# Hybrid transformer block: state-space, softmax and stick-breaking attention, convolution, feed-forward

A Trainium2 kernel in raw Bass, and a series of changes to it. Each change is traced through the code, then its result is given.

The kernel streams weight slots through `RAW` into the split pairs `WH` and `WL`, and `product` adds three matmuls per tile to recover precision; engines are ordered by explicit semaphores. The softmax attention runs `n = NT * FOX_HEADS`, which is 32 steps, one per head and block of 128 queries. In a step the tensor engine puts logits in PSUM bank `4 + i % 2`, VectorE finds the maximum, ScalarE writes `Exp` into one of four `TT` slots, and VectorE scales that slot in place by the reciprocal of the sum. Two iterations later `turn` transposes the slot into bank 6, `p_turned` copies it to `PT`, and after four steps `values` multiplies `PT` with `VTOK_F` into bank 7 for `output` to copy. The counts `lg_ready`, `nm_ready`, `p_exp`, `pn_ready`, `tr_ready`, `pt_ready`, `pv_done` and `ot_ready` carry the order, and the same loop computes the `za` projection in between.

## The inputs

The reference program's inputs, by name, type and shape:

~~~text
x: float32 [1, 512, 1024]
c: float32 [1, 1024]
w_ada: float32 [1024, 3072]
b_ada: float32 [3072]
norm_w: float32 [1024]
w_in: float32 [1024, 8472]
conv_w: float32 [4, 1280]
conv_b: float32 [1280]
dt_bias: float32 [16]
a_log: float32 [16]
d_skip: float32 [16]
ssm_norm_w: float32 [1024]
b_f: float32 [8]
b_gate: float32 [2048]
w_proj_ssm: float32 [1024, 1024]
w_proj_att: float32 [1024, 1024]
w_out: float32 [1024, 1024]
final_norm_w: float32 [1024]
p_2: float32 [2, 1, 512, 256]
a_pw1_w_2: float32 [1, 1024, 2048]
a_pw1_b_2: float32 [1, 2048]
a_dw_w_2: float32 [1, 31, 1024]
a_dw_b_2: float32 [1, 1024]
a_ln_g_2: float32 [1, 1024]
a_ln_b_2: float32 [1, 1024]
a_pw2_w_2: float32 [1, 1024, 1024]
a_pw2_b_2: float32 [1, 1024]
b_wq_2: float32 [1, 1024, 1024]
kv_wk_2: float32 [1024, 1024]
kv_wv_2: float32 [1024, 1024]
b_wo_2: float32 [1, 1024, 1024]
ln_mix_g_2: float32 [2, 1024]
ln_mix_b_2: float32 [2, 1024]
ffn_w_up_2: float32 [2, 1024, 2816]
ffn_w_gate_2: float32 [2, 1024, 2816]
ffn_conv_w_2: float32 [2, 3, 2816]
ffn_conv_b_2: float32 [2, 2816]
ffn_w_down_2: float32 [2, 2816, 1024]
ple_w_gate_2: float32 [2, 1024, 1024]
ple_w_proj_2: float32 [2, 256, 1024]
ln_ffn_g_2: float32 [2, 1024]
ln_ffn_b_2: float32 [2, 1024]
~~~

## The kernel

This version passes the check below. Parts that the changes do not touch are left out, as marked.

~~~python
from contextlib import ExitStack
import numpy as np
import concourse.bass as bass
from concourse import mybir
F32 = mybir.dt.float32
F32R = mybir.dt.float32r
BF16 = mybir.dt.bfloat16
ACT = mybir.ActivationFunctionType
ALU = mybir.AluOpType
AX_X = mybir.AxisListType.X
P = 128
D = 1024
T = 512
KC = D // P
NT = T // P
SSM_HEADS, SSM_P, SSM_N, SSM_GROUPS = 16, 64, 64, 2
SSM_INNER = SSM_HEADS * SSM_P
HPG = SSM_HEADS // SSM_GROUPS
CONV_K = 4
XBC = SSM_INNER + 2 * SSM_GROUPS * SSM_N
XBC_C = XBC // P
FOX_HEADS = 8
SB_HEADS, SB_DIM = 16, 64
DW_K = 31
PAD = DW_K - 1
PE_TAPS = 11
FFN = 2816
FC = FFN // P
FCONV_K = 3
PLE = 256
PC = PLE // P
LN_EPS, RMS_EPS = 1e-5, 1e-6
ALPHA = float((2.0 * 2) ** 0.25)
NEG = -1e30
HALF_ULP = 2.0 ** -24
# ... lines 36 to 44 left out
SMALL = 32 + FOX_HEADS
DOWN_S = 3
STAGES = [("xbc", XBC_C // 2), ("q", 4), ("z", 4), ("k", 4), ("ssm_out", 8), ("v", 4), ("za", 4), ("att_out", 8),
# ... lines 48 to 55 left out
NSLOTS = _g
COUNT = dict(STAGES)
# ... lines 58 to 65 left out
NPAR = _c
class Step:
    def __init__(self, first, turn=0):
        self.first, self.turn = first, turn
    def val(self, mul=1, add=0):
        return mul * self.first + add + 2 * mul * self.turn
    def half(self, mul=1, add=0):
        return (mul * self.first + add) // 2 + mul * self.turn
    def odd(self, mul=1, add=0):
        return (mul * self.first + add) % 2
class Chain:
    def __init__(self, eng, sem):
        self.eng, self.sem, self.base, self.k = eng, sem, 0, 0
    def did(self, ins):
        ins.then_inc(self.sem, 1)
        self.k += 1
    def settle(self, but=0):
        self.eng.wait_ge(self.sem, self.base + self.k - but)
# ... lines 84 to 86 left out
    def one(s):
        if chain:
            chain.base, chain.k = begin + s.val(per), 0
        body(s)
        assert not chain or chain.k == per, (chain.k, per)
# ... lines 92 to 102 left out
def build(nc, w, w_ada, w_small, w_ple, p_t, x_t, par, out):
    with ExitStack() as ctx:
        KB = 1024
        base = (nc.sbuf_base + 31) // 32 * 32
        def at(name, kb, shape, dt=F32):
            return nc.alloc_sbuf_tensor_at(name, shape, dt, offset=base + int(kb * KB))
        def sem(name):
            return ctx.enter_context(nc.semaphore(name))
        X = at("X", 0, [P, KC, T])
        H = at("H", 16, [P, KC, T], F32R)
        L = at("L", 32, [P, KC, T], F32R)
        RAW = at("RAW", 48, [P, 2, 16, P])
        WH = at("WH", 64, [P, 2, 16, P], F32R)
        WL = at("WL", 80, [P, 2, 16, P], F32R)
        A = 96
        TT = at("TT", 188, [P, 4, T])
        CS = at("CS", 196, [P, T])
        MISC = 198
        ADA = [at(f"ADA{k}", (A + 12 * k) if k < 6 else (16, 32)[k - 6], [P, 3 * D]) for k in range(KC)]
        ADAS = at("ADAS", A + 72, [P, 3 * D])
        XN = at("XN", A + 0, [P, KC, T])
        XC = at("XC", A + 0, [P, XBC_C, T])
        CE = at("CE", A + 20, [P, HPG, T])
        XD = at("XD", A + 36, [P, NT, SSM_INNER])
        XDD = at("XDD", A + 52, [P, NT, SSM_INNER])
        ST = at("ST", A + 68, [P, 3, T])
        SELE = at("SELE", A + 68, [P, HPG, P], F32R)
        BTOK = at("BTOK", A + 74, [P, NT, P])
        CBM = at("CBM", A + 76, [P, 2, T])
        MT = at("MT", A + 80, [P, 2, T])
        SM = at("SM", A + 84, [P, 4, T])
        ZS = at("ZS", A + 36, [P, KC, T])
        YHS = at("YHS", A + 36, [P, KC, T], F32R)
        YH = at("YH", A + 68, [P, KC, T], F32R)
        YL = at("YL", A + 20, [P, KC, T], F32R)
        P1 = at("P1", A + 0, [P, KC, T])
        QK = at("QK", A + 52, [P, 2 * KC, T])
        VTOK_F = at("VTOK_F", A + 20, [P, NT, D])
        VTOK = at("VTOK", A + 0, [P, NT, D])
        YLA = at("YLA", A + 52, [P, KC, T], F32R)
        PT = at("PT", A + 84, [P, NT, T])
        ZA = at("ZA", A + 36, [P, KC, T])
        MH = at("MH", A + 36, [P, KC, T], F32R)
        ML = at("ML", A + 20, [P, KC, T], F32R)
        SBC = sum(T - P * k for k in range(NT))
        EX = [at(f"EX{i}", A + 36 + 5 * i, [P, SBC]) for i in range(2)]
        EXH = [at(f"EXH{i}", A + 16 + 5 * i, [P, SBC], F32R) for i in range(2)]
        EXL = [at(f"EXL{i}", A + 26 + 5 * i, [P, SBC], F32R) for i in range(2)]
        AT = [at("AT0", A + 46, [P, SBC]), at("AT1", A + 84, [P, SBC])]
        HC = at("HC", A + 0, [P, KC, PAD + T])
        CV = at("CV", A + 20, [P, KC, T])
        DG = at("DG", A + 36, [P, 2, 2, PE_TAPS, P], F32R)
        CVB = at("CVB", A + 60, [P, 1, T])
        DW = at("DW", A + 62, [P, 2, PE_TAPS * KC], F32R)
        DWC = at("DWC", A + 66, [P, 2, 2, PE_TAPS])
        HCH = at("HCH", A + 68, [P, 2, PAD + T], F32R)
        HCL = at("HCL", A + 73, [P, 2, PAD + T], F32R)
        FH = at("FH", A + 0, [P, FC, T], F32R)
        FL = at("FL", A + 44, [P, FC, T], F32R)
        PPL = at("PPL", A + 88, [P, PC, T], F32R)
        PWR = at("PWR", A + 36, [P, PC, D])
        WPH = at("WPH", A + 44, [P, PC, D], F32R)
        WPL = at("WPL", A + 52, [P, PC, D], F32R)
        PR = at("PR", A + 60, [P, PC, T])
        PPH = at("PPH", A + 64, [P, PC, T], F32R)
        PO = at("PO", A + 0, [P, KC, T])
        PAR = at("PAR", MISC, [P, NPAR])
        o = MISC + NPAR * 4 / KB
        o = int(o * 32 + 1) / 32
        def small(name, shape, dt=F32):
            nonlocal o
            t = at(name, o, shape, dt)
            n = int(np.prod(shape[1:])) * (2 if dt == BF16 else 4)
            o += (n + 31) // 32 * 32 / KB
            return t
        IDENT = small("IDENT", [P, P])
        TRI = small("TRI", [P, P])
        IDB = small("IDB", [P, P], BF16)
        M_FOX = small("M_FOX", [P, P], BF16)
        M_SB = small("M_SB", [P, P], BF16)
        M_SSM = small("M_SSM", [P, P], BF16)
        ADAV = small("ADAV", [P, 3 * KC])
        GX = small("GX", [P, KC])
        CSIL = small("CSIL", [P, KC])
        COLS = small("COLS", [P, 6])
        MEANC, ONEC, NEGC, EPS_LN, EPS_RMS, SGN = (COLS[:, i:i + 1] for i in range(6))
        STAT = small("STAT", [P, 3, NT * FOX_HEADS])
        TOK = small("TOK", [P, 3, NT, SSM_HEADS])
        EL = small("EL", [P, HPG, NT])
        AEXP = small("AEXP", [P, 1])
        CSX = small("CSX", [P, T], F32R)
        SEL = small("SEL", [P, 64], F32R)
        TRIR = small("TRIR", [P, P + 1], F32R)
        assert base + o * KB <= nc.sbuf_usable_end, (o, (nc.sbuf_usable_end - base) / KB)
        SWR = at("SWR", A + 84, [P, KC, SMALL])
        SWH = at("SWH", A + 86, [P, KC, SMALL], F32R)
        SWL = at("SWL", A + 88, [P, KC, SMALL], F32R)
        PS = ctx.enter_context(nc.psum_tensor("PS", [P, 8, T], F32))
        NB, MB = PS[:, 4, :], PS[:, 5, :]
        def col(name, i=0, n=1):
            return PAR[:, PCOL[name] + i:PCOL[name] + i + n]
        def dcol(name, i):
            if isinstance(i, int):
                return col(name, i)
            return PAR[:, bass.ds(i + PCOL[name], 1)]
        def rows(t, i, n):
            return t[:, i:i + n, :] if isinstance(i, int) else t[:, bass.ds(i, n), :]
# ... lines 210 to 250 left out
        ADA_PARTS = (1, 0, 2)
        N_X, N_SSM, N_FINAL, N_CONV, N_MIX0, N_OUT0, N_MIX1, N_OUT1 = range(8)
        LN_OF = {N_CONV: 0, N_MIX0: 1, N_OUT0: 2, N_MIX1: 3, N_OUT1: 4}
# ... lines 254 to 257 left out
        K_PART = [range(0), range(0, 4), range(4, 8), range(0)]
        GATE_LAG = 3
        def ple_bank(layer, j):
            return 2 * ((GROUP0[f"gate{layer}"] + 1) % 2) if j % 2 else 6
        SB_OFF = {0: 0, 1: T, 3: T + 3 * P, 2: 2 * T}
        SB_PARTS = (slice(T, SBC), slice(0, T))
# ... lines 264 to 280 left out
            def select(t, op, fill, cm, step):
                nc.gpsimd.affine_select(out=t[:], in_=t[:], compare_op=op, fill=fill, base=0,
                                        pattern=[[step, P]], channel_multiplier=cm).then_inc(const_ready, 1)
# ... lines 284 to 321 left out
        def _(pe):
            own = None
            def product(ps, wh, wl, xh, xl, start, stop):
                nc.tensor.matmul(ps, wh, xh, start=start, stop=False)
                nc.tensor.matmul(ps, wh, xl, start=False, stop=False)
                return nc.tensor.matmul(ps, wl, xh, start=False, stop=stop)
# ... lines 328 to 342 left out
            def gemm(stage, units, ready=None):
                def one(s):
                    first = isinstance(s.val(), int) and s.val() == 0
                    slot(s, stage, units, ready if first else None)
                steps(pe, None, COUNT[stage], 0, one, head=2 if stage == "xbc" else 1 if ready else 0)
            def slot_step(i, stage, units):
                j, k = divmod(i, KC)
                p, b = (SLOT0[stage] + j) % 2, (GROUP0[stage] + j) % 2
                if k == 0:
                    pe.wait_ge(w_lo, SLOT0[stage] + j + 1)
                    pe.wait_ge(bank_free, GROUP0[stage] + j - 1)
                for u, (xh, xl) in enumerate(units):
                    n = u * KC + k
                    mm = product(PS[:, 2 * b + u, :], WH[:, p, n, :], WL[:, p, n, :], xh[:, k, :], xl[:, k, :], k == 0,
                                 k == KC - 1)
                if k == KC - 1:
                    mm.then_inc(slot_done, 1)
            hl, ylh = (H, L), (YH, YL)
            def normed(n):
                return h_ready, lambda k: KC * n + k + 1
# ... lines 363 to 379 left out
            def norm(n):
                for m in range(KC):
                    pe.wait_ge(sq_ready, KC * n + m + 1)
                    nc.tensor.matmul(NB, MEANC.to_broadcast([P, P]), TT[:, m % 2, :], start=m == 0,
                                     stop=m == KC - 1).then_inc(sq_used, 1)
            def mean(n):
                pe.wait_ge(sum_ready, LN_OF[n] + 1)
                nc.tensor.matmul(MB, MEANC.to_broadcast([P, P]), TT[:, 2, :], start=True,
                                 stop=True).then_inc(mean_ready, 1)
# ... lines 389 to 401 left out
            def xt(i):
# ... lines 403 to 405 left out
                for j in range(4):
                    mm = nc.tensor.transpose(PS[:, 6 + i % 2, j * P:(j + 1) * P],
                                             XC[:, 4 * half + j, c * P:(c + 1) * P], IDENT[:])
                mm.then_inc(xt_ps, 1)
            pe.wait_ge(xc_ready, COUNT["xbc"])
# ... lines 411 to 413 left out
            for c in range(NT):
                mm = nc.tensor.transpose(PS[:, 4, c * P:(c + 1) * P], XC[:, KC, c * P:(c + 1) * P], IDENT[:])
            mm.then_inc(bt_ps, 1)
            slot(Step(1), "q", (hl, hl))
            pe.wait_ge(dt_rows, 1)
            src = [CS, SM[:, 3, :], SM[:, 1, :]]
            for i in range(3):
                for c in range(NT):
                    j = (i * NT + c) * SSM_HEADS
                    mm = nc.tensor.transpose(PS[:, 5, j:j + SSM_HEADS], src[i][0:SSM_HEADS, c * P:(c + 1) * P],
                                             IDENT[0:SSM_HEADS, 0:SSM_HEADS])
            mm.then_inc(tok_ps, 1)
            for i in range(2, 2 * NT):
# ... lines 427 to 429 left out
            for g in range(SSM_GROUPS):
                r = slice(g * SSM_N, (g + 1) * SSM_N)
                for c in range(NT):
                    cc = slice(c * P, (c + 1) * P)
                    mm = nc.tensor.matmul(PS[:, 4 + g, cc], XC[r, KC, cc], XC[r, KC + 1, cc], start=True, stop=True)
                mm.then_inc(cb_ps, 1)
            pe.wait_ge(csx_lo, 1)
            pe.wait_ge(sele_ready, 1)
            for r in range(HPG):
                if r < 2:
                    pe.wait_ge(xt_used, 2 * NT - 1 + r)
                else:
                    pe.wait_ge(e_exp, r - 1)
                nc.tensor.matmul(PS[:, 6 + r % 2, :], SELE[:, r, :], CSX[:], start=True, stop=True).then_inc(e_ps, 1)
            pe.wait_ge(cb_ready, 2)
            for c in range(NT - 1):
                if c:
                    pe.wait_ge(st_ready, c)
                for g in range(SSM_GROUPS):
                    mm = nc.tensor.matmul(PS[g * 64:g * 64 + 64, 5, :], BTOK[:, c, g * SSM_N:(g + 1) * SSM_N],
                                          XDD[:, c, g * T:(g + 1) * T], start=True, stop=True)
                mm.then_inc(st_ps, 1)
            def seg(h):
# ... lines 453 to 456 left out
                ps = PS[:, 6 + h % 2, :]
                nc.tensor.matmul(ps, SEL[:, h:h + 1].to_broadcast([P, P]), CSX[:], start=True, stop=False)
                nc.tensor.matmul(ps, IDB[:], M_SSM[:].unsqueeze(1).to_broadcast([P, NT, P]), start=False,
                                 stop=True).then_inc(seg_ps, 1)
            def y(h):
                i, u = divmod(h, 2)
                g, r = divmod(h, HPG)
                pe.wait_ge(mt_ready, h + 1)
                if u == 0 and i >= 2:
                    pe.wait_ge(y_used, i - 1)
                if h == 0:
                    pe.wait_ge(st_ready, NT - 1)
                    pe.wait_ge(ce_ready, HPG)
                for c in range(NT):
                    cc = slice(c * P, (c + 1) * P)
                    ps = PS[u * 64:u * 64 + 64, 4 + i % 2, cc]
                    mm = nc.tensor.matmul(ps, XD[:, c, h * 64:h * 64 + 64], MT[:, h % 2, cc], start=c == 0,
                                          stop=True, skip_group_check=True)
                    if c:
                        mm = nc.tensor.matmul(ps, ST[g * 64:g * 64 + 64, c - 1, r * 64:r * 64 + 64],
                                              CE[g * 64:g * 64 + 64, r, cc], start=False, stop=True,
                                              skip_group_check=True)
# ... lines 479 to 487 left out
                slot(Step(j), "k", (hl, hl))
                if j == 0:
                    norm(N_SSM)
            gemm("ssm_out", ((YHS, YL), hl), normed(N_SSM))
            token_major("v")
            def logits(i):
                h, qb = divmod(i, NT)
                n = (qb + 1) * P
                if i < 2:
                    pe.wait_ge(bank_free, GROUP0["v"] + COUNT["v"])
                else:
                    pe.wait_ge(p_exp, i - 1)
                ps = PS[:, 4 + i % 2, :]
                nc.tensor.matmul(ps[:, qb * P:n], IDB[:], M_FOX[:], start=True, stop=False, skip_group_check=True)
                nc.tensor.matmul(ps[:, 0:n], QK[:, h, qb * P:n], QK[:, KC + h, 0:n], start=False, stop=False,
                                 skip_group_check=True)
                nc.tensor.matmul(ps[:, 0:n], SEL[:, 32 + h:33 + h].to_broadcast([P, P]), CSX[:, 0:n], start=False,
                                 stop=True, skip_group_check=True).then_inc(lg_ready, 1)
            def turn(i):
                h, qb = divmod(i, NT)
                pe.wait_ge(pn_ready, i + 1)
                if i:
                    pe.wait_ge(pt_ready, i)
                for kc in range(qb + 1):
                    mm = nc.tensor.transpose(PS[:, 6, kc * P:(kc + 1) * P], TT[:, i % 4, kc * P:(kc + 1) * P], IDENT[:])
                mm.then_inc(tr_ready, 1)
            def values(h):
                pe.wait_ge(pt_ready, NT * (h + 1))
                if h:
                    pe.wait_ge(ot_ready, h)
                for kc in range(NT):
                    mm = nc.tensor.matmul(PS[:, 7, kc * P:T], VTOK_F[:, kc, h * P:(h + 1) * P], PT[:, kc, kc * P:T],
                                          start=kc == 0, stop=True, skip_group_check=True)
                mm.then_inc(pv_done, 1)
            n = NT * FOX_HEADS
            for i in range(n + 3):
                if i < n:
                    logits(i)
                    slot_step(i, "za", (hl, hl))
                if i >= 3 and (i - 3) % NT == NT - 1:
                    values((i - 3) // NT)
                if 2 <= i < n + 2:
                    turn(i - 2)
            gemm("att_out", ((YH, YLA), hl), (ya_lo, lambda k: k + 1))
            gemm("w_out", ((MH, ML), (MH, ML)), (mg_lo, lambda k: k + 1))
            norm(N_FINAL)
            def taps(s, ahead):
                p = s.odd(1, -ahead)
                pe.wait_ge(dg_ready, s.val(1, 1 - ahead))
                pe.wait_ge(hc_lo, s.val(1, 1 - ahead))
                for k in range(PE_TAPS):
                    mm = product(PS[:, 6 + p, :], DG[:, p, 0, k, :], DG[:, p, 1, k, :], HCH[:, p, k:k + T],
                                 HCL[:, p, k:k + T], k == 0, k == PE_TAPS - 1)
                mm.then_inc(cp_ps, 1)
            def pw1(s):
                first = isinstance(s.val(), int) and s.val() == 0
                slot(s, "pw1", (hl, hl), normed(N_FINAL) if first else None)
                if not first:
                    taps(s, 1)
            steps(pe, None, KC, 0, pw1, head=1)
            taps(Step(KC - 1), 0)
            mean(N_CONV)
            norm(N_CONV)
            gemm("pw2", (ylh, ylh), normed(N_CONV))
            def feed_forward(layer, n_mix, n_out):
                gate = f"gate{layer}"
                def ple(j):
# ... lines 555 to 574 left out
                def one(s):
                    for part in range(DOWN_S):
                        pe.wait_ge(ff_lo, FC * layer + min(KC * (part + 1), FC))
                        slot(s, down, ((FH, FL), (FH, FL)), last=part == DOWN_S - 1, mul=DOWN_S, part=part,
                             ks=min(KC, FC - part * KC))
# ... lines 580 to 586 left out
            def zs(h):
# ... lines 588 to 593 left out
                flat = PS[:, 4 * (h % 2):4 * (h % 2) + 3, :].rearrange("p b t -> p (b t)")
                for kc in (0, 1, 3, 2):
                    w = T - kc * P
                    reg = flat[:, SB_OFF[kc]:SB_OFF[kc] + w]
                    nc.tensor.matmul(reg, QK[r, KC + c, kc * P:(kc + 1) * P], QK[r, c, kc * P:T], start=kc != 3,
                                     stop=True, skip_group_check=True)
                    mm = nc.tensor.matmul(reg[:, 0:P], IDB[:], M_SB[:], start=False, stop=True, skip_group_check=True)
                mm.then_inc(sz_ps, 1)
            def tri(h):
# ... lines 603 to 605 left out
                for ex, ready in ((EXH[h % 2], sp_hi), (EXL[h % 2], sp_lo)):
                    pe.wait_ge(ready, 2 * h + 1)
                    for kc in (1, 2, 3, 0):
                        if kc == 0:
                            pe.wait_ge(ready, 2 * h + 2)
                        for jc in range(kc, NT):
                            o = SB_OFF[kc] + (jc - kc) * P
                            w = T - jc * P
                            lhs = TRIR[:, 0:P] if kc == jc else TRIR[:, P:P + 1].to_broadcast([P, P])
                            mm = nc.tensor.matmul(flat[:, o:o + w], lhs, ex[:, SB_OFF[jc]:SB_OFF[jc] + w],
                                                  start=False, stop=True, skip_group_check=True)
                mm.then_inc(tri_done, 1)
            def sb_values(h):
                pb = (h % 2) * 64
                pe.wait_ge(a_ready, h + 1)
                if h >= 2:
                    pe.wait_ge(so_ready, h - 1)
                for kc in range(NT):
                    mm = nc.tensor.matmul(PS[pb:pb + 64, 4 * (h % 2) + 3, kc * P:T], VTOK[:, kc, h * 64:h * 64 + 64],
                                          AT[h % 2][:, SB_OFF[kc]:SB_OFF[kc] + T - kc * P], start=kc == 0,
                                          stop=True, skip_group_check=True)
                mm.then_inc(sb_pv, 1)
# ... lines 628 to 637 left out
        def _(act):
# ... lines 639 to 641 left out
            def split_hi(s, mul, g):
                if isinstance(s.val(), int) and s.val(mul, g) >= NSLOTS:
                    return
                p = s.odd(mul, g)
                act.wait_ge(raw_in[p], 16 * s.half(mul, g) + 16)
                if not (isinstance(s.val(), int) and s.val(mul, g) < 2):
                    act.wait_ge(slot_done, s.val(mul, g - 1))
                a(WH[:, p], RAW[:, p], ACT.Copy).then_inc(w_hi, 1)
            def slots(stage, body, per=0, tail=0, head=0):
                g0 = SLOT0[stage]
                def one(s):
                    split_hi(s, 1, g0 + 1)
                    body(s, s.odd(1, GROUP0[stage]))
                steps(act, own, COUNT[stage], per, one, tail=tail, head=head)
            def evacuated(s, stage):
                act.wait_ge(slot_done, s.val(1, SLOT0[stage] + 1))
            def squares(n, src, ready=None):
                tables("sqrt_and_others")
                for m in range(KC):
                    if ready:
                        act.wait_ge(ready[0], ready[1] + m + 1)
                    if KC * n + m >= 2:
                        act.wait_ge(sq_used, KC * n + m - 1)
                    a(TT[:, m % 2, :], src[:, m, :], ACT.Square).then_inc(sq_ready, 1)
                act.wait_ge(sq_used, KC * (n + 1))
                a(TT[:, 2, :], NB, ACT.Sqrt, bias=EPS_LN if n in LN_OF else EPS_RMS).then_inc(std_ready, 1)
            def norm_hi(n, dst, hi, bias=None, func=ACT.Identity, ms=range(KC)):
                for m in ms:
                    act.wait_ge(t_ready, KC * n + m + 1)
                    if bias is None:
                        a(hi[:, m, :], dst[:, m, :], ACT.Copy).then_inc(hi_ready, 1)
                    else:
                        a(hi[:, m, :], dst[:, m, :], func, bias=bias(m))
                        a(dst[:, m, :], dst[:, m, :], func, bias=bias(m)).then_inc(hi_ready, 1)
            for k in range(KC):
                act.dma_start(ADA[k][:], w_ada[k]).then_inc(ada_in[k], 16)
            act.wait_ge(par_in, 16)
            a(CSIL[:], col("c", 0, KC), ACT.Silu).then_inc(c_ready, 1)
            a(AEXP[0:SSM_HEADS], PAR[0:SSM_HEADS, PCOL["a_log"]:PCOL["a_log"] + 1], ACT.Exp).then_inc(c_ready, 1)
            act.wait_ge(sw_in, 16)
            a(SWH[:], SWR[:], ACT.Copy).then_inc(sw_hi, 1)
# ... lines 683 to 687 left out
            for m in range(KC):
                act.wait_ge(t_ready, m + 1)
                a(H[:, m, :], XN[:, m, :], ACT.Identity, bias=ADAV[:, m:m + 1], scale=GX[:, m:m + 1])
                a(XN[:, m, :], XN[:, m, :], ACT.Identity, bias=ADAV[:, m:m + 1],
                  scale=GX[:, m:m + 1]).then_inc(hi_ready, 1)
            def xbc(s, p):
# ... lines 694 to 700 left out
            act.wait_ge(dt_u, 2)
            a(SM[0:SMALL, 1, :], SM[0:SMALL, 1, :], ACT.Exp).then_inc(dt_e, 1)
            act.wait_ge(dt_w, 1)
            a(SM[0:SMALL, 3, :], SM[0:SMALL, 2, :], ACT.Ln).then_inc(dt_l, 1)
# ... lines 705 to 708 left out
            act.wait_ge(dt_x, 1)
            a(SM[0:SSM_HEADS, 1, :], SM[0:SSM_HEADS, 1, :], ACT.Exp).then_inc(dt_d, 1)
            act.wait_ge(cb_ps, 2)
            for g in range(SSM_GROUPS):
                a(CBM[:, g, :], PS[:, 4 + g, :], ACT.Copy).then_inc(cb_ready, 1)
            for r in range(HPG):
                act.wait_ge(e_ps, r + 1)
                a(EL[:, r, :], PS[:, 6 + r % 2, P - 1::P], ACT.Exp)
                a(CE[:, r, :], PS[:, 6 + r % 2, :], ACT.Exp).then_inc(e_exp, 1)
            def copy(stage, dst, m0, scale):
                def body(s, p):
                    evacuated(s, stage)
                    act.wait_ge(bank_free, s.val(1, GROUP0[stage]))
                    a(rows(dst, s.val(2, m0), 2), PS[:, 2 * p:2 * p + 2, :], ACT.Copy,
                      scale=scale).then_inc(bank_free, 1)
                return body
# ... lines 725 to 729 left out
            for h in range(SSM_HEADS):
# ... lines 731 to 734 left out
                act.wait_ge(seg_ready, h + 1)
                a(MT[:, h % 2, :], MT[:, h % 2, :], ACT.Exp).then_inc(seg_exp, 1)
            def z(s, p):
                evacuated(s, "z")
                act.wait_ge(bank_free, s.val(1, GROUP0["z"]))
                a(rows(ZS, s.val(2), 2), PS[:, 2 * p:2 * p + 2, :], ACT.Silu).then_inc(bank_free, 1)
# ... lines 741 to 744 left out
            def gates(stage, bias0, name):
                def body(s, p):
                    evacuated(s, stage)
                    a(TT[:, p, :], PS[:, 2 * p + 1, :], ACT.Sigmoid,
                      bias=dcol(name, s.val(1, bias0))).then_inc(sig_ready, 1)
                return body
            def v_copy(stage, vtok):
# ... lines 752 to 761 left out
                    squares(N_SSM, XC, (yz_ready, 0))
                else:
                    norm_hi(N_SSM, XC, YHS, ms=K_PART[j])
                copy("k", QK, KC, 1.0)(Step(j), (GROUP0["k"] + j) % 2)
            tables("sigmoid_and_others")
            slots("ssm_out", gates("ssm_out", 0, "b_gate"))
            slots("v", v_copy("v", VTOK_F))
            tables("exp_and_others")
            def p_turned(i):
                h, qb = divmod(i, NT)
                act.wait_ge(tr_ready, i + 1)
                if qb == 0 and h:
                    act.wait_ge(pv_done, h)
                a(PT[:, 0:qb + 1, qb * P:(qb + 1) * P],
                  PS[:, 6, 0:(qb + 1) * P].rearrange("p (k q) -> p k q", q=P), ACT.Copy).then_inc(pt_ready, 1)
            n = NT * FOX_HEADS
            def za(j):
                act.wait_ge(slot_done, SLOT0["za"] + j + 1)
                act.wait_ge(bank_free, GROUP0["za"] + j)
                b = (GROUP0["za"] + j) % 2
                a(ZA[:, 2 * j:2 * j + 2, :], PS[:, 2 * b:2 * b + 2, :], ACT.Silu).then_inc(bank_free, 1)
            def gated_hi(m):
                act.wait_ge(ya_ready, m + 1)
                a(YH[:, m, :], QK[:, m, :], ACT.Copy).then_inc(ya_hi, 1)
            for i in range(n + 2):
                j = i // KC
                if i % KC == 2 and i < n:
                    split_hi(Step(j), 1, SLOT0["za"] + 1)
                if i % KC == 4 and j:
                    za(j - 1)
                if i < n:
                    w_ = (i % NT + 1) * P
                    act.wait_ge(nm_ready, i + 1)
                    if i >= 4:
                        act.wait_ge(tr_ready, i - 3)
                    a(TT[:, i % 4, 0:w_], PS[:, 4 + i % 2, 0:w_], ACT.Exp, bias=STAT[:, 0, i:i + 1],
                      accum_out=STAT[:, 1, i:i + 1]).then_inc(p_exp, 1)
                if i >= 2:
                    p_turned(i - 2)
                if i % NT == 1 and i // NT >= GATE_LAG and i < n:
                    gated_hi(i // NT - GATE_LAG)
            gated_hi(FOX_HEADS - GATE_LAG)
            za(COUNT["za"] - 1)
            for m in range(FOX_HEADS - GATE_LAG + 1, FOX_HEADS):
                gated_hi(m)
            tables("sigmoid_and_others")
            def att_out(s, p):
                gates("att_out", KC, "b_gate")(s, p)
                act.wait_ge(mg_ready, s.val(1, 1))
                a(rows(MH, s.val(), 1), rows(P1, s.val(), 1), ACT.Copy).then_inc(mg_hi, 1)
            slots("att_out", att_out)
            slots("w_out", lambda s, p: None)
            act.wait_ge(bank_free, GROUP0["w_out"] + COUNT["w_out"])
            squares(N_FINAL, X)
            norm_hi(N_FINAL, X, H)
            def load_ple(layer):
                act.dma_start(PWR[:], w_ple[layer]).then_inc(ple_in, 16)
                act.dma_start(PR[:], p_t[layer]).then_inc(ple_in, 16)
            def split_ple_hi(layer):
                act.wait_ge(ple_in, 32 * (layer + 1))
                a(WPH[:], PWR[:], ACT.Copy)
                a(PPH[:], PR[:], ACT.Copy).then_inc(ple_hi, 1)
            tables("sigmoid_and_others")
            a(DW[:, 0, :], col("dw_w", 0, PE_TAPS * KC), ACT.Copy).then_inc(dw_hi, 1)
            def pw1(s, p):
                gates("pw1", KC, "pw1_b")(s, p)
                act.wait_ge(bank_free, s.val(1, GROUP0["pw1"] + 1))
                q = s.odd()
                a(HCH[:, q:q + 1, :], rows(HC, s.val(), 1), ACT.Copy).then_inc(hc_hi, 1)
# ... lines 831 to 838 left out
            def feed_forward(layer, n_mix, n_out):
                def ple(j):
                    act.wait_ge(pg_ready, KC // 2 * layer + j + 1)
                    b = ple_bank(layer, j)
                    a(PO[:, 2 * j:2 * j + 2, :], PS[:, b:b + 2, :], ACT.Copy).then_inc(pg_used, 1)
# ... lines 844 to 851 left out
                def gate_body(s, p):
                    evacuated(s, gate)
                    act.wait_ge(bank_free, s.val(1, GROUP0[gate]))
                    a(TT[:, 0:2, :], PS[:, 2 * p:2 * p + 2, :], ACT.Sigmoid).then_inc(sig_ready, 1)
                tables("sigmoid_and_others")
                slots(gate, gate_body)
                up = f"up{layer}"
                def up_body(s, p):
                    act.wait_ge(gc_ready, s.val(1, FC * layer + 1))
                    a(TT[:, p, :], TT[:, 3, :], ACT.Silu).then_inc(sl_ready, 1)
                    act.wait_ge(bank_free, s.val(1, GROUP0[up] + 1))
                    a(rows(FH, s.val(), 1), TT[:, 3:4, :], ACT.Copy).then_inc(ff_hi, 1)
                tables("silu_and_others")
                slots(up, up_body)
                down = f"down{layer}"
                def down_one(s):
                    for part in range(DOWN_S):
                        split_hi(s, DOWN_S, SLOT0[down] + part + 1)
# ... lines 870 to 877 left out
            def weights(h):
                flat = PS[:, 4 * (h % 2):4 * (h % 2) + 3, :].rearrange("p b t -> p (b t)")[:, 0:SBC]
                act.wait_ge(tri_done, h + 1)
                if h >= 2:
                    act.wait_ge(sb_pv, h - 1)
                a(AT[h % 2][:], flat, ACT.Exp).then_inc(a_ready, 1)
            for i in range(SB_HEADS):
                ex = EX[i % 2]
# ... lines 886 to 888 left out
                own.settle()
                own.did(a(ex[:], ex[:], ACT.Exp, scale=-1.0))
                if i:
                    weights(i - 1)
                own.settle()
                for cc in SB_PARTS:
                    a(ex[:, cc], ex[:, cc], ACT.Ln, bias=1.0).then_inc(sz_exp, 1)
                for n, cc in enumerate(SB_PARTS):
                    act.wait_ge(sp_ready, 2 * i + n + 1)
# ... lines 898 to 906 left out
            for m in range(KC):
                act.wait_ge(t_ready, KC * N_OUT1 + m + 1)
                a(X[:, m, :], X[:, m, :], ACT.Identity, bias=col("out_b", KC + m)).then_inc(out_ready, 1)
        @block.vector
        def _(dve):
# ... lines 912 to 922 left out
                def one(s):
                    split_lo(s, 1, g0 + 1)
                    body(s, s.odd(1, GROUP0[stage]))
                steps(dve, own, COUNT[stage], per, one, tail=tail, head=head)
            def evacuated(s, stage, mul=1, more=0):
                dve.wait_ge(slot_done, s.val(mul, SLOT0[stage] + 1 + more))
            def free(s, stage, ins):
                ins.then_inc(bank_free, 1)
            def earlier_free(s, stage):
                dve.wait_ge(bank_free, s.val(1, GROUP0[stage]))
# ... lines 933 to 937 left out
                def low(m):
                    dve.wait_ge(hi_ready, KC * n + m + 1)
                    v.tensor_tensor(lo[:, m, :], dst[:, m, :], hi[:, m, :].bitcast(F32),
                                    ALU.subtract).then_inc(h_ready, 1)
# ... lines 942 to 948 left out
            def center(n, src):
                dve.wait_ge(mean_ready, LN_OF[n] + 1)
                for m in range(KC):
                    v.tensor_tensor(src[:, m, :], src[:, m, :], MB, ALU.subtract).then_inc(cen_ready, 1)
# ... lines 953 to 981 left out
            def modulation(part):
                cc = slice(part * KC, (part + 1) * KC)
                own.did(v.tensor_tensor(ADAV[:, cc], PS[:, 5 + part // 2, cc], col("b_ada", part * KC, KC), ALU.add))
# ... lines 985 to 1022 left out
            R = slice(0, SMALL)
# ... lines 1024 to 1049 left out
            S = slice(0, SSM_HEADS)
# ... lines 1051 to 1077 left out
                def scaled(dst, which):
                    return v.tensor_tensor(dst[:, c, fs].rearrange("p (h d) -> p h d", d=SSM_P), ps,
                                           TOK[:, which, c, hs].unsqueeze(2).to_broadcast([P, 8, SSM_P]), ALU.mult)
# ... lines 1081 to 1109 left out
            for h in range(SSM_HEADS):
# ... lines 1111 to 1115 left out
                v.tensor_tensor(MT[:, h % 2, :], MT[:, h % 2, :], CBM[:, h // HPG, :], ALU.mult).then_inc(mt_ready, 1)
                if h % 2 == 0 and h:
                    i = h // 2 - 1
                    dve.wait_ge(y_ps, 2 * i + 2)
# ... lines 1120 to 1136 left out
            def ssm_out(s, p):
                earlier_free(s, "ssm_out")
                dve.wait_ge(sig_ready, s.val(1, SIG0["ssm_out"] + 1))
                free(s, "ssm_out", v.tensor_tensor(rows(P1, s.val(), 1), PS[:, 2 * p:2 * p + 1, :], TT[:, p:p + 1, :],
                                                   ALU.mult))
            slots("ssm_out", ssm_out)
            slots("v", lambda s, p: None)
            n = NT * FOX_HEADS
            def gated(m):
                dve.wait_ge(bank_free, GROUP0["za"] + m // 2 + 1)
                v.tensor_tensor(QK[:, m, :], QK[:, m, :], ZA[:, m, :], ALU.mult).then_inc(ya_ready, 1)
            def gated_lo(m):
                dve.wait_ge(ya_hi, m + 1)
                v.tensor_tensor(YLA[:, m, :], QK[:, m, :], YH[:, m, :].bitcast(F32), ALU.subtract).then_inc(ya_lo, 1)
            def output(h):
                dve.wait_ge(pv_done, h + 1)
                v.tensor_copy(QK[:, h, :], PS[:, 7, :]).then_inc(ot_ready, 1)
            for i in range(n + 1):
                if i % KC == 2:
                    split_lo(Step(i // KC), 1, SLOT0["za"] + 1)
                if i < n:
                    w_ = (i % NT + 1) * P
                    dve.wait_ge(lg_ready, i + 1)
                    own.did(v.tensor_reduce(STAT[:, 2, i:i + 1], PS[:, 4 + i % 2, 0:w_], AX_X, ALU.max))
                    own.settle()
                    v.tensor_scalar(STAT[:, 0, i:i + 1], STAT[:, 2, i:i + 1], -1.0, None, ALU.mult).then_inc(nm_ready, 1)
                if i:
                    j = i - 1
                    h, qb = divmod(j, NT)
                    w_ = (qb + 1) * P
                    dve.wait_ge(p_exp, j + 1)
                    own.did(v.reciprocal(STAT[:, 2, j:j + 1], STAT[:, 1, j:j + 1]))
                    own.settle()
                    v.tensor_scalar(TT[:, j % 4, 0:w_], TT[:, j % 4, 0:w_], STAT[:, 2, j:j + 1], None,
                                    ALU.mult).then_inc(pn_ready, 1)
                    if qb == 2 and h:
                        output(h - 1)
                if i % NT == 0 and i // NT >= GATE_LAG and i < n:
                    dve.wait_ge(ot_ready, i // NT - GATE_LAG + 1)
                    gated(i // NT - GATE_LAG)
                if i % NT == 2 and i // NT >= GATE_LAG:
                    gated_lo(i // NT - GATE_LAG)
            dve.wait_ge(ot_ready, FOX_HEADS - 1)
            gated(FOX_HEADS - GATE_LAG)
            gated_lo(FOX_HEADS - GATE_LAG)
            for m in range(FOX_HEADS - GATE_LAG + 1, FOX_HEADS - 1):
                gated(m)
            output(FOX_HEADS - 1)
            dve.wait_ge(ot_ready, FOX_HEADS)
            gated(FOX_HEADS - 1)
            for m in range(FOX_HEADS - GATE_LAG + 1, FOX_HEADS):
                gated_lo(m)
            def att_out(s, p):
                earlier_free(s, "att_out")
                dve.wait_ge(sig_ready, s.val(1, SIG0["att_out"] + 1))
                ins = v.tensor_tensor(TT[:, p:p + 1, :], PS[:, 2 * p:2 * p + 1, :], TT[:, p:p + 1, :], ALU.mult)
                free(s, "att_out", ins)
                dve.wait_ge(bank_free, s.val(1, GROUP0["att_out"] + 1))
                p1 = rows(P1, s.val(), 1)
                v.tensor_tensor(p1, p1, TT[:, p:p + 1, :], ALU.add).then_inc(mg_ready, 1)
                dve.wait_ge(mg_hi, s.val(1, 1))
                v.tensor_tensor(rows(ML, s.val(), 1), p1, rows(MH, s.val(), 1).bitcast(F32),
# ... lines 1199 to 1215 left out
            def taps_added(s, ahead, between=None):
# ... lines 1217 to 1222 left out
                own.settle()
                own.did(v.tensor_tensor(TT[:, 2:3, :], TT[:, 2:3, :], cv, ALU.add))
            def pw1(s, p):
                dve.wait_ge(sig_ready, s.val(1, SIG0["pw1"] + 1))
                free(s, "pw1", v.scalar_tensor_tensor(rows(HC, s.val(), 1)[:, :, PAD:PAD + T],
                                                      PS[:, 2 * p:2 * p + 1, :], dcol("pw1_b", s.val()),
                                                      TT[:, p:p + 1, :], ALU.add, ALU.mult))
                dve.wait_ge(bank_free, s.val(1, GROUP0["pw1"] + 1))
                cv, hc = rows(CV, s.val(), 1), rows(HC, s.val(), 1)
# ... lines 1232 to 1236 left out
                for n, k in enumerate(range(PE_TAPS, DW_K)):
                    w_ = dcol("dw_w", s.val(1, k * KC))
                    src, dst = hc[:, :, k:k + T], dsts[n % 2]
                    if n == 0:
                        own.did(v.tensor_scalar(dst, src, w_, dcol("dw_b", s.val()), ALU.mult, ALU.add))
                    elif n == 1:
                        own.did(v.tensor_scalar(dst, src, w_, None, ALU.mult))
                    else:
                        own.settle(1)
                        own.did(v.scalar_tensor_tensor(dst, src, w_, dst, ALU.mult, ALU.add))
                    if n == 2:
                        dve.wait_ge(hc_hi, s.val(1, 1))
# ... lines 1249 to 1251 left out
                both = lambda: own.did(v.tensor_tensor(cv, cv, CVB[:], ALU.add))
                if isinstance(s.val(), int) and s.val() == 0:
                    both()
                    own.settle()
# ... lines 1256 to 1263 left out
            own.settle()
            v.tensor_copy(TT[:, 2, 0:1], TT[:, 2, 0:1]).then_inc(sum_ready, 1)
            center(N_CONV, CV)
            norm_out(N_CONV, CV, CV, lambda m: col("ln_g", m), YH, YL)
            for m in range(KC):
                own.did(v.tensor_scalar(X[:, m, :], X[:, m, :], ALPHA, col("pw2_b", m), ALU.mult, ALU.add))
            def split_ple_lo(layer):
                dve.wait_ge(ple_hi, layer + 1)
                own.did(v.tensor_tensor(WPL[:], PWR[:], WPH[:].bitcast(F32), ALU.subtract))
                v.tensor_tensor(PPL[:], PR[:], PPH[:].bitcast(F32), ALU.subtract).then_inc(ple_lo, 1)
# ... lines 1274 to 1276 left out
            def sums(s, last=None):
                for u in range(2):
                    own.settle()
                    own.did(v.tensor_tensor(acc, acc, X[:, s.val(2, u), :] if isinstance(s.val(), int) else
                                            rows(X, s.val(2, u), 1).rearrange("p a t -> p (a t)"), ALU.add))
# ... lines 1282 to 1295 left out
            def ln_front(n):
                own.settle()
                v.tensor_copy(X[:, 0, 0:1], X[:, 0, 0:1]).then_inc(sum_ready, 1)
                center(n, X)
# ... lines 1300 to 1340 left out
                def down_one(s):
                    for part in range(DOWN_S):
                        split_lo(s, DOWN_S, SLOT0[down] + part + 1)
                    added(down, DOWN_S, DOWN_S - 1)(s, s.odd(1, GROUP0[down]))
# ... lines 1345 to 1382 left out
def _unit(w, m, k0=0):
    blk = w[k0 * P:(k0 + KC) * P, m * P:(m + 1) * P]
    if blk.shape[0] < KC * P:
        blk = np.concatenate([blk, np.zeros((KC * P - blk.shape[0], P), w.dtype)])
    return blk.reshape(KC, P, P).transpose(1, 0, 2)
# ... lines 1388 to 1398 left out
    def ffn(layer):
        return [pairs(i["ple_w_gate_2"][layer]), both(i["ffn_w_up_2"][layer], i["ffn_w_gate_2"][layer]),
                down(i["ffn_w_down_2"][layer])]
# ... lines 1402 to 1422 left out
def kernel(**inputs):
# ... lines 1424 to 1441 left out
    aps = [nc.dram_tensor(k, a.shape, F32, kind="ExternalInput").ap() for k, a in arrays.items()]
    out = nc.dram_tensor("out", (P, KC, T), F32, kind="ExternalOutput").ap()
# ... lines 1444 to 1447 left out
~~~

## The check

Each version is built for the chip and then run in the instruction-level simulator with its race detector on. The run must end, and the outputs must be finite and agree with the reference within bounds. A version can fail by a data race (a PSUM bank conflict among them), a semaphore race, a deadlock, NaN or inf, wrong values, a read of memory that it has not written, or a refusal by the build. The simulator fills memory that was never written with NaN and refuses most reads of bytes that still belong to an earlier tile.

## Change 1, to the kernel above

~~~diff
--- before.py
+++ after.py
@@ -509,7 +509,7 @@
                 if i:
                     pe.wait_ge(pt_ready, i)
                 for kc in range(qb + 1):
-                    mm = nc.tensor.transpose(PS[:, 6, kc * P:(kc + 1) * P], TT[:, i % 4, kc * P:(kc + 1) * P], IDENT[:])
+                    mm = nc.tensor.transpose(PS[:, 6, kc * P:(kc + 1) * P], TT[:, i % 2, kc * P:(kc + 1) * P], IDENT[:])
                 mm.then_inc(tr_ready, 1)
             def values(h):
                 pe.wait_ge(pt_ready, NT * (h + 1))
~~~

The tensor engine's `turn(i)` now takes its transpose input from `TT[:, i % 2, ...]` instead of `TT[:, i % 4, ...]`. Two things are to be checked: whether the `TT` slot that `turn(i)` reads is the one whose scaling `pn_ready` at `i + 1` announces, and whether ScalarE's wait on `tr_ready` at `i - 3` keeps its next `Exp` out of a slot that `turn` has yet to read.

VectorE raises `pn_ready` to `i + 1` when it has scaled `TT[:, j % 4, 0:w_]` for `j = i`. At steps 0 and 1 the two index forms agree. `turn(2)` waits for `pn_ready` of 3, which announces slot 2, but `i % 2` sends it to slot 0. That slot holds the probabilities of step 0, and ScalarE fills it again at step 4.

At step 4 ScalarE runs `act.wait_ge(tr_ready, i - 3)`, a wait for 1, which covers `turn(0)` only. Its other wait, `nm_ready` of 5, follows `logits(4)`, and the tensor engine issues `logits(4)` ahead of `turn(2)` in the same iteration. In the other direction `turn(2)` needs `pn_ready` of 3 and `pt_ready` of 2, and both are reached without the `Exp` of step 4.

So `Exp` writes columns 0 to 127 of slot 0 while `turn(2)` transposes them, and no wait stands between the two: a data race. The wrong step's probabilities are a second fault, but outputs are compared only after the run.

Verdict: it fails with a data race.

Result: the version failed with a data race.

~~~text
RaceCondition: Single-core race (core 0)
READ(TT_55) without proper synchronization with prior op WRITE(TT_55) which is Activation instruction #159, but this READ is only synchronized with Activation instructions through #158.
Prior Instruction I-6797 : ACT Activation wait:S[tr_ready]>=1 out=[dt.float32@TT_55_set:[[2048, 128], [1, 128]], dt.float32@STAT_126_set+36:[[96, 128], [1, 1]]] in=[dt.float32@PS_set+2048:[[4096, 128], [1, 128]], dt.float32@STAT_126_set+4:[[96, 128], [1, 1]], 1, 0] func=ActivationFunctionType.Exp  update:S[p_exp]++1
[cut]
~~~

## Change 2, to the kernel above

~~~diff
--- before.py
+++ after.py
@@ -1167,9 +1167,9 @@
                     dve.wait_ge(p_exp, j + 1)
                     own.did(v.reciprocal(STAT[:, 2, j:j + 1], STAT[:, 1, j:j + 1]))
                     own.settle()
-                    v.tensor_scalar(TT[:, j % 4, 0:w_], TT[:, j % 4, 0:w_], STAT[:, 2, j:j + 1], None,
+                    v.tensor_scalar(TT[:, j % 2, 0:w_], TT[:, j % 2, 0:w_], STAT[:, 2, j:j + 1], None,
                                     ALU.mult).then_inc(pn_ready, 1)
-                    if qb == 2 and h:
+                    if qb == 1 and h:
                         output(h - 1)
                 if i % NT == 0 and i // NT >= GATE_LAG and i < n:
                     dve.wait_ge(ot_ready, i // NT - GATE_LAG + 1)
~~~

VectorE's scaling by the reciprocal now works in place on `TT[:, j % 2, 0:w_]` instead of `TT[:, j % 4, 0:w_]`, and `output(h - 1)` is issued at `qb == 1` instead of `qb == 2`. Two things are to be checked: whether the earlier wait on `pv_done` in `output` is met without a cycle among the engines, and whether the scaled slot is the one ScalarE's `Exp` wrote for step `j`.

At `qb == 1`, `output(h - 1)` stands in VectorE's iteration `4h + 2` and waits for `pv_done` of `h`. The matching `values(h - 1)` needs `pt_ready` of `4h`, from `p_turned(4h - 1)` in ScalarE's iteration `4h + 1`. The `Exp` ahead of it needs `nm_ready` of `4h + 2`, which VectorE gave one iteration earlier. No cycle forms.

`Exp` fills slot `j % 4` and `turn(j)` reads slot `j % 4`, while the scaling writes slot `j % 2`. For `j = 31` that is slot 1, which `turn(29)` reads. Up to `j = 30` the iteration's `dve.wait_ge(lg_ready, i + 1)` follows `logits(j + 1)`, issued after `turn(j - 2)`; the Trainium skill's "TensorE: Matmul & The Clock Gate" states that matmuls complete in program order.

At `i = 32` the guard `if i < n` drops that wait. The remaining wait on another engine, `p_exp` of 32, follows `logits(31)`, which is issued before `turn(29)` in iteration 31. The scaling writes slot 1 while `turn(29)` may still read it: a data race. The wrongly scaled probabilities would show only in the later comparison.

Verdict: it fails with a data race.

Result: the version failed with a data race.

~~~text
RaceCondition: Single-core race (core 0)
WRITE(TT_55) without proper synchronization with prior op READ(TT_55) which is PE instruction #2250, but this WRITE is only synchronized with PE instructions through #2243.
Prior Instruction I-2492 :  PE Matmult wait:S[pt_ready]>=29 out=[dt.float32@PS_set+3072:[[4096, 128], [1, 128]]] in=[dt.float32@IDENT_116_set:[[128, 128], [1, 128]], dt.float32@TT_55_set+512:[[2048, 128], [1, 128]]] start_tensor_calc=True stop_tensor_calc=True is_transpose=True tile_size=(128, 128) tile_position=(0, 0) 
[cut]
~~~

## Change 3, to the kernel above

~~~diff
--- before.py
+++ after.py
@@ -520,14 +520,14 @@
                                           start=kc == 0, stop=True, skip_group_check=True)
                 mm.then_inc(pv_done, 1)
             n = NT * FOX_HEADS
-            for i in range(n + 3):
+            for i in range(n + 2):
                 if i < n:
                     logits(i)
                     slot_step(i, "za", (hl, hl))
-                if i >= 3 and (i - 3) % NT == NT - 1:
-                    values((i - 3) // NT)
-                if 2 <= i < n + 2:
-                    turn(i - 2)
+                if 1 <= i <= n:
+                    turn(i - 1)
+                if i >= 2 and (i - 2) % NT == NT - 1:
+                    values((i - 2) // NT)
             gemm("att_out", ((YH, YLA), hl), (ya_lo, lambda k: k + 1))
             gemm("w_out", ((MH, ML), (MH, ML)), (mg_lo, lambda k: k + 1))
             norm(N_FINAL)
~~~

In the tensor engine's softmax loop `turn` moves from two steps behind `logits` to one, `values` follows `turn` and comes one iteration sooner, and the loop is one iteration shorter. Two things are to be checked: whether the `pt_ready` waits in `turn` and `values` can be met while ScalarE still calls `p_turned(i - 2)`, and whether `values(h)` reads `PT` before `p_turned` overwrites it for the next head.

ScalarE's iteration `i` issues `Exp` of step `i`, then `p_turned(i - 2)`. The tensor engine's iteration `i` issues `logits(i)`, then `turn(i - 1)`, which needs `pt_ready` of `i - 1`, given by `p_turned(i - 2)`. The `Exp` in front of that copy needs `nm_ready` of `i + 1`, hence `logits(i)`, already issued, and `tr_ready` of `i - 3`. The copy itself needs `tr_ready` of `i - 1`, from the previous iteration's `turn(i - 2)`. The other wait in `turn(i - 1)`, `pn_ready` of `i`, comes from VectorE's iteration `i`, which needs `logits(i)` and `p_exp` of `i`. `values(h)` falls in iteration `4h + 5` and needs `pt_ready` of `4h + 4`, which `turn(4h + 4)` just before it also needed. Its `ot_ready` of `h` comes from VectorE's iteration `4h + 3`. The last one, `values(7)` in iteration 33, needs `p_turned(31)`, which is in ScalarE's iteration 33.

The first write to `PT` for head `h + 1` is `p_turned(4h + 4)`, where `qb` is 0, so it waits for `pv_done` of `h + 1`. That increment sits on the last matmul of `values(h)`, and the copy stands in ScalarE's iteration `4h + 6`. Every read of `PT` for head `h` is complete before the overwrite.

Verdict: it passes the check.

Result: the version passed the check.
